# A change to a kernel

A Trainium2 kernel in raw Bass. Each change is traced through the code before it is run; then its result is given, and at the end why.

## The inputs

From the reference program:

~~~python
D_MODEL = 1024
BATCH = 1
SEQ = 128
DEPTH = 2
DEC_BATCH = 1
DEC_SEQ = 512
PAST_LEN = 128
GRID_W = 64
ROPE_BASE = 10000.0
EPS = 1e-6
Q_BLOCK = 128
H_M = 4
DK_M = 64
DV_M = 128
MLSTM_CHUNK = 64
F_BIAS = 3.0
H_A = 8
Q_RANK = 384
KV_RANK = 256
NOPE_A = 64
ROPE_A = 32
V_A = 64
H_D = 4
DK_D = 64
DV_D = 128
D_FF = 4 * D_MODEL
IN_SPLITS = (H_M * DK_M, H_M * DK_M, H_M * DV_M, H_M * DV_M, 4 * H_M,
             Q_RANK, KV_RANK, ROPE_A,
             H_D * 2 * DK_D, H_D * 2 * DK_D, H_D * DV_D,
             3 * D_MODEL)
IN_COLS = (2 * H_M * DK_M + 2 * H_M * DV_M + 4 * H_M + Q_RANK + KV_RANK + ROPE_A
           + 4 * H_D * DK_D + H_D * DV_D + 3 * D_MODEL)
kernel_name = "hybrid_mlstm_mla_diffattn_dit_step"
~~~

The reference program's inputs, by name, type and shape:

~~~text
x_prompt: float32 [1, 128, 1024]
x_sample: float32 [1, 512, 1024]
c: float32 [1, 1024]
cache_mla_ckv: float32 [1, 2, 128, 256]
cache_mla_krope: float32 [1, 2, 128, 32]
cache_diff_k: float32 [1, 2, 128, 4, 128]
cache_diff_v: float32 [1, 2, 128, 4, 128]
state_mlstm_C: float32 [1, 2, 2, 4, 64, 128]
state_mlstm_n: float32 [1, 2, 2, 4, 64]
state_mlstm_m: float32 [1, 2, 2, 4]
c_ctx: float32 [1024]
w_mod: float32 [2, 1024, 6144]
b_mod: float32 [2, 6144]
norm1_g: float32 [2, 1024]
w_in: float32 [2, 1024, 6832]
mlstm_gate_b: float32 [2, 16]
mlstm_norm_g: float32 [2, 512]
mla_q_norm_g: float32 [2, 384]
mla_w_q_up: float32 [2, 384, 768]
mla_kv_norm_g: float32 [2, 256]
mla_w_kv_up: float32 [2, 256, 1024]
diff_lambda: float32 [2, 4, 64]
diff_norm_g: float32 [2, 512]
w_br_mlstm: float32 [2, 512, 1024]
w_br_mla: float32 [2, 512, 1024]
w_br_diff: float32 [2, 512, 1024]
w_out: float32 [2, 1024, 1024]
norm2_g: float32 [2, 1024]
w_ff1: float32 [2, 1024, 4096]
w_ff2: float32 [2, 4096, 1024]
final_norm_g: float32 [1024]
~~~

## The kernel

This version passes the check below. Parts that the changes do not touch are left out, as marked.

~~~python
import math
from contextlib import ExitStack
import numpy as np
import concourse.bass as bass
from concourse import mybir
D = 1024
CTX, LAT, PAST = 128, 512, 128
DEPTH = 2
T = CTX + LAT
TK = T + PAST
HALF = T // 2
P = 128
KD = D // P
H_M, DK_M, DV_M = 4, 64, 128
H_A, NOPE, ROPE, V_A = 8, 64, 32, 64
Q_RANK, KV_RANK = 384, 256
KQ, KKV = Q_RANK // P, KV_RANK // P
H_D, DK_D, DV_D = 4, 64, 128
# ... lines 19 to 22 left out
UNITS = 2 * H_M
ROWS = 32 + H_M
BLK = 1024
MOD_BLOCKS = 6 * D * KD // BLK
# ... lines 27 to 33 stand in the diff
    DENSE += _n
BLOCKS = MOD_BLOCKS + DENSE
RAW, SPLIT = 4, 2
# ... lines 37 to 43 stand in the diff
    for _ in range(_n):
# ... lines 45 to 47 left out
USE_STAGES = [("norm1", 1), ("mv", 2), ("mg", 1), ("mq", 2), ("mk", 2), ("mo", 4),
# ... lines 49 to 55 stand in the diff
    FIRST_USE[_name] = USES
# ... lines 57 to 64 left out
FIRST_SQ, SQUARES = {}, 0
for _name, _n in SQ_STAGES:
    FIRST_SQ[_name] = SQUARES
# ... lines 68 to 72 left out
NORMS = {"norm1": 0, "mn": 1, "qn": 5, "kn": 6, "dn": 7, "norm2": 11}
# ... lines 74 to 76 left out
    at, out = 0, {}
# ... lines 78 to 92 left out
def trunk(nc, xT, condT, consts, small_d, past_d, w_d, yT, o_ckv, o_kr, o_dk, o_dv, o_C, o_n, o_m):
# ... lines 94 to 96 left out
    with ctx:
        base = [(nc.sbuf_base + 63) // 64 * 64]
        def at(name, shape, offset, dt=f32):
            return nc.alloc_sbuf_tensor_at(name, shape, dt, offset=offset)
# ... lines 101 to 104 left out
        def sem(name):
            return ctx.enter_context(nc.semaphore(name))
# ... lines 107 to 112 left out
        num_sb = at("num_sb", [P, UNITS, T], y_at)
# ... lines 114 to 116 left out
        mod = sb("mod", [P, 48, 2])
        scale1, scale2 = sb("scale1", [P, KD, 2]), sb("scale2", [P, KD, 2])
# ... lines 119 to 121 left out
        sq = sb("sq", [P, 2, T])
        t1, t2 = sb("t1", [P, T]), sq[:, 1, :]
        stage = sb("stage", [P, 2, T])
        A0 = base[0]
        qm, km = at("qm", [P, 2, T], A0), at("km", [P, 2, T], A0 + 5120)
        vm = at("vm", [P, 5, 512], A0 + 10240)
# ... lines 128 to 134 stand in the diff
        c_new, n_new = at("c_new", [DK_M, UNITS, DV_M], A0 + 62720), at("n_new", [DK_M, UNITS], A0 + 66816)
        q_a, o_a = at("q_a", [96, H_A, T], A0), at("o_a", [P, 4, T], A0)
        k_a = at("k_a", [96, H_A, TK], A0 + 20480)
        qn_hi, qn_lo = at("qn_hi", [P, KQ, T], A0 + 20480, f32r), at("qn_lo", [P, KQ, T], A0 + 28160, f32r)
        acq = at("acq", [P, KQ, T], A0 + 35840)
        oa_hi, oa_lo = at("oa_hi", [P, 4, T], A0 + 20480, f32r), at("oa_lo", [P, 4, T], A0 + 30720, f32r)
        v_a, ckv = at("v_a", [P, 6, 512], A0 + 45056), at("ckv", [P, KKV, TK], A0 + 45056)
# ... lines 142 to 145 left out
        v_d = at("v_d", [P, 6, 512], A0 + 22528)
# ... lines 147 to 150 left out
        big = [ctx.enter_context(nc.psum_tensor(f"big{b}", [P, 2, 512], f32)) for b in range(2)]
        two = ctx.enter_context(nc.psum_tensor("two", [P, 2, 512], f32))
        last_two = ctx.enter_context(nc.psum_tensor("last_two", [P, 2, 512], f32))
        one = [last_two[:, b, :] for b in range(2)]
        def c_(name, rows_=slice(0, P)):
            return cst[rows_, CONST[name][0]:CONST[name][1]]
        def s_(name, rows_=slice(0, P)):
            return small[rows_, SMALL[name][0]:SMALL[name][1]]
        ones, ident = c_("ones"), c_("ident")
# ... lines 160 to 167 left out
        raw_loaded = [sem(f"raw_loaded{i}") for i in range(RAW)]
        mod_block_used = sem("mod_block_used")
        split_ready, block_used = sem("split_ready"), sem("block_used")
        ready, free = [sem("ready_a"), sem("ready_b")], [sem("free_a"), sem("free_b")]
# ... lines 172 to 177 stand in the diff
        head_sum, head_sum_free = sem("head_sum"), sem("head_sum_free")
        sq_ready, sq_used = sem("sq_ready"), sem("sq_used")
        rs_ready, rs_used = sem("rs_ready"), sem("rs_used")
        whole, hi_done, lo_done = sem("whole"), sem("hi_done"), sem("lo_done")
        src_ready = sem("src_ready")
# ... lines 183 to 186 left out
        arg_ready, e_ready, a_ready, a_used = sem("arg_ready"), sem("e_ready"), sem("a_ready"), sem("a_used")
        num_ready, num_copied = sem("num_ready"), sem("num_copied")
# ... lines 189 to 194 left out
        qnope_copied, v_copied = sem("qnope_copied"), sem("v_copied")
# ... lines 196 to 200 left out
        kr_stored, diff_stored = sem("kr_stored"), sem("diff_stored")
# ... lines 202 to 204 left out
        def wait_free(pe, l, i, more=0):
            pe.wait_ge(free[i % 2], l * (USES // 2) + more + i // 2 + 1)
        def wait_ready(e, l, i, more=0):
            e.wait_ge(ready[i % 2], l * (USES // 2) + more + i // 2 + 1)
# ... lines 209 to 215 left out
        LATE = 4
# ... lines 217 to 276 left out
        def _(pe):
# ... lines 278 to 303 left out
            def project_tokens(l, first_use, first_block, arrived=None):
                wait_free(pe, l, first_use)
                wait_free(pe, l, first_use + 1)
                outs = [big[0][:, 0, :], big[0][:, 1, :], big[1][:, 0, :], big[1][:, 1, :], two[:, 0, :]]
                for b in range(4):
                    block_start(l, first_block + b)
                    slot = (first_block + b) % SPLIT
                    if arrived is not None:
                        pe.wait_ge(lo_done, arrived(2 * b + 1))
                    for t in range(5):
                        for kk in range(2):
                            k = 2 * b + kk
                            wh, wl = w_hi[:, slot, 512 * kk:512 * kk + 512], w_lo[:, slot, 512 * kk:512 * kk + 512]
                            ah, al = act_hi[:, k, P * t:P * t + P], act_lo[:, k, P * t:P * t + P]
                            first = mm(outs[t], ah, wh, start=k == 0, stop=False)
                            if t == 0 and kk == 0 and first_block + b:
                                first.then_inc(block_used, 1)
                            mm(outs[t], al, wh, start=False, stop=False)
# ... lines 322 to 338 stand in the diff
                    pe.wait_ge(sq_ready, l * SQUARES + FIRST_SQ[name] + h + 1)
                    if h >= 2:
                        pe.wait_ge(head_sum_free, l * 8 + n - 1)
                    for a in range(2):
                        last = mm((two, last_two)[h % 2][:, a, 0:HALF], ones, sq[:, h % 2, a * HALF:(a + 1) * HALF],
                                  start=True, stop=True)
                    last.then_inc(head_sum, 1)
            def mod_rows(l, c, out):
                for q in range(4):
                    place = PLACES["mod"][4 * c + q]
                    pe.wait_ge(raw_loaded[place % RAW], l * (16 * BLOCKS // RAW) + 16 * (place // RAW + 1))
                    for kk in range(2):
                        for half in range(2):
                            r = 32 * (2 * half + kk)
                            a = 512 * kk + 256 * half
                            last = mm(out[r:r + 32, :], cond[:, 2 * q + kk, :], raw[:, place % RAW, a:a + 256],
# ... lines 355 to 360 stand in the diff
                for j in range(4):
# ... lines 362 to 368 stand in the diff
                for p in range(4):
                    u, b = FIRST_USE[name] + 4 * p, FIRST_BLOCK[name] + 3 * p
                    for g in range(2):
                        if head_norm and p == 0:
                            head_sums(l, head_norm, (2 * g, 2 * g + 1))
                        project(l, u + g, b + g, 1, KD, act_hi, act_lo)
                    project(l, u + 2, b + 2, 2, 4, o_hi, o_lo,
                            arrived=(lambda k: l * SPLITS + FIRST_SPLIT[split_name] + k + 1) if p == 0 else None)
# ... lines 377 to 422 left out
            pe.wait_ge(cst_loaded, 32)
# ... lines 424 to 445 stand in the diff
                    mm(two[:, 1, ROWS * t:ROWS * t + ROWS], rows[0][:, P * t:P * t + P], ident[0:ROWS, 0:ROWS],
                       start=True, stop=True)
                for j in range(2):
                    last = mm(two[:, 0, P * j:P * j + P], km[:, j, 0:CTX], ident, start=True, stop=True)
                last.then_inc(colsT_ready, 1)
# ... lines 451 to 462 left out
                def m_scores(i):
# ... lines 464 to 470 left out
                    mm(t[:, 0, 0:q1 - q0], km[par:par + 64, pair, s0:s0 + P], qm[par:par + 64, pair, q0:q1],
                       start=True, stop=True).then_inc(ready[b], 1)
                def m_values(i):
                    u, j = divmod(i, 5)
                    d, h, par, pair, row = unit(u)
# ... lines 476 to 482 stand in the diff
                    q0, q1 = span(u, j)
                    pe.wait_ge(a_ready, l * 40 + i + 1)
# ... lines 485 to 490 stand in the diff
                    else:
                        mm(one[0][:, q0 - CTX:q1 - CTX], v, A, start=False, stop=j == 3)
                        mm(big[0][0:ROWS, 1, q0 - CTX:q1 - CTX], den_sel[:, u, :], A, start=False,
                           stop=u == UNITS - 1 and j == 3).then_inc(a_used, 1)
                broadcast(0)
                m_scores(0)
                for i in range(40):
# ... lines 498 to 512 stand in the diff
                    mm(two[0:DK_M, u // 4, P * (u % 4):P * (u % 4) + P], kw[:, u, :], vm[:, 0, P * h:P * h + P],
                       start=True, stop=True)
                    last = mm(one[1][0:DK_M, u:u + 1], kw[:, u, :], ones[:, 0:1], start=True, stop=True)
                last.then_inc(state_ready, 1)
# ... lines 517 to 540 left out
                for i in range(3):
# ... lines 542 to 544 left out
                    for tt in range(2):
                        t = 2 * i + tt
                        for kk in range(KKV):
# ... lines 548 to 553 left out
                            last = mm(ps[:, tt, :], ah, wl, start=False, stop=kk == KKV - 1)
                    last.then_inc(ready[b], 1)
                pe.wait_ge(roped, l * 11 + 3)
                pe.wait_ge(kn_copied, l + 1)
                pe.wait_ge(v_copied, l * 2 + 1)
# ... lines 559 to 567 stand in the diff
                attend(l, "da", 2, 40, 8, lambda h, m: q_d[64 * m:64 * m + 64, h, :],
                       lambda h, m: k_d[64 * m:64 * m + 64, h, :],
                       lambda h, c: v_d[:, c, P * h:P * h + P], H_D, prob_d, probT_d)
                pe.wait_ge(o_copied, l * 24 + 24)
# ... lines 572 to 578 stand in the diff
                    project(l, FIRST_USE["ff"] + 8, FIRST_BLOCK["ff"] + 8, 8, KD, ff_hi, ff_lo,
# ... lines 580 to 590 stand in the diff
                    if sources_wait is not None:
                        act.wait_ge(src_ready, sources_wait(k))
                    if k >= 2:
                        act.wait_ge(sq_used, l * SQ_USED + FIRST_SQ_USED[first_sq] + k - 1)
                    f(sq[:, k % 2, :], ap, ACT.Square).then_inc(sq_ready, 1)
            def inverse_root(l, use, norm, n):
                t, b, _ = buf(use)
                act.wait_ge(rs_used, l * N_NORMS + norm + 1)
                wait_ready(act, l, use)
                f(two_parts(rs[:, :]), halves(t), ACT.Ln, bias=eps, scale=1.0 / n).then_inc(free[b], 1)
                act.drain()
                f(rs[:, :], rs[:, :], ACT.Exp, scale=-0.5).then_inc(rs_ready, 1)
# ... lines 603 to 623 left out
            def merge(l, name, first_gate):
                for m in range(8):
                    use = FIRST_USE[name] + 4 * (m // 2) + m % 2
                    wait_ready(act, l, use)
                    act.wait_ge(y_done, l * 24 + first_gate + m + 1)
                    t, b, _ = buf(use)
                    f(two_parts(stage[:, m % 2, :]), halves(t), ACT.Tanh, scale=0.5).then_inc(free[b], 1)
                    act.drain().then_inc(gate_ready, 1)
# ... lines 632 to 670 left out
            with act.Fori(0, DEPTH) as l:
# ... lines 672 to 674 left out
                f(lam_tmp[:, 0:2], lam_tmp[:, 0:2], ACT.Exp).then_inc(lam_exps, 1)
                def keep_row(c, src):
# ... lines 677 to 686 stand in the diff
                f(vm[:, 0:2, :], big[0][:, :, :], ACT.Copy).then_inc(free[0], 1)
                f(vm[:, 2:4, :], big[1][:, :, :], ACT.Copy).then_inc(free[1], 1)
                f(vm[:, 4, :], two[:, 0, :], ACT.Copy).then_inc(vm_ready, 1)
# ... lines 690 to 695 left out
                for name, n, dst, s in (("mq", 2, qm, DK_M ** -0.5), ("mk", 2, km, 1.0)):
                    for m in range(n):
                        wait_ready(act, l, FIRST_USE[name] + m)
                        t, b, _ = buf(FIRST_USE[name] + m)
                        f(two_parts(dst[:, m, :]), halves(t), ACT.Copy, scale=s).then_inc(free[b], 1)
                act.drain().then_inc(qk_ready, 1)
                for m in range(4):
# ... lines 703 to 709 stand in the diff
                act.dma_start(o_m[l, H_M:UNITS, :], rows[1][32:32 + H_M, 0:1]).then_inc(state_stored, 16)
                act.wait_ge(colsT_ready, l + 1)
                f(acol[:, :, :], two[:, 1, 0:5 * ROWS].rearrange("p (t r) -> p t r", r=ROWS), ACT.Copy)
                f(ktok[:, :], two[:, 0, 0:256], ACT.Copy)
# ... lines 714 to 745 stand in the diff
                f(n_new[:, :], one[1][0:DK_M, 0:UNITS], ACT.Copy).then_inc(state_copied, 1)
# ... lines 747 to 749 left out
                for k in range(KQ):
                    wait_ready(act, l, FIRST_USE["acq"] + k)
                    t, b, _ = buf(FIRST_USE["acq"] + k)
                    f(two_parts(acq[:, k, :]), halves(t), ACT.Copy).then_inc(free[b], 1)
                head_norms(l, "mn", num_sb, om_hi, lambda h: stage[:, h % 2, :], "om")
                act.wait_ge(lo_done, l * SPLITS + FIRST_SPLIT["om"] + 4)
                merge(l, "merge_m", 0)
                act.wait_ge(y_done, l * 24 + 8 + 2)
# ... lines 758 to 764 stand in the diff
                    wait_ready(act, l, FIRST_USE["ckv"] + k)
# ... lines 766 to 772 stand in the diff
                act.dma_start(o_ckv[l], ckv[:, :, 0:CTX]).then_inc(ckv_stored, 16)
                scale = (NOPE + ROPE) ** -0.5
# ... lines 775 to 809 left out
                merge(l, "merge_a", 8)
                act.wait_ge(y_done, l * 24 + 16 + 2)
# ... lines 812 to 824 stand in the diff
                    act.wait_ge(roped, l * 11 + 3 + max(m - 1, 0))
                    t, b, _ = buf(use)
                    f(two_parts(stage[:, m % 2, :]), halves(t), ACT.Copy, scale=DK_D ** -0.5 if m < 4 else 1.0)\
                        .then_inc(free[b], 1)
# ... lines 829 to 842 stand in the diff
                        last = f(act_hi[:, k, a:b], y[:, k, a:b], ACT.Identity, bias=mod[:, 24 + k, g:g + 1])
                    last.then_inc(hi_done, 1)
                with act.Fori(0, FF_CHUNKS) as c:
# ... lines 846 to 852 left out
                    def round_ff(m):
                        act.wait_ge(whole, l * SPLITS + c * 8 + (FIRST_SPLIT["ff"] + m + 1))
                        f(ff_hi[:, m, :], stage[:, m % 2, :], ACT.Copy).then_inc(hi_done, 1)
                    relu(0)
                    for m in range(8):
                        if m + 1 < 8:
# ... lines 859 to 865 stand in the diff
            v = nc.vector
# ... lines 867 to 872 stand in the diff
                    dve.wait_ge(gate_ready, l * 24 + gate + 1)
                    wait_ready(dve, l, use)
                    t, b, _ = buf(use)
                    dst = y[:, m, :] if first else t1[:, :]
                    v.scalar_tensor_tensor(two_parts(dst), two_parts(stage[:, m % 2, :]), 1.0, halves(t), ALU.add,
                                           ALU.mult).then_inc(free[b], 1)
                    dve.drain()
                    if first:
                        dve.drain().then_inc(y_done, 1)
                    else:
                        v.tensor_tensor(y[:, m, :], y[:, m, :], t1[:, :], ALU.add).then_inc(y_done, 1)
                        dve.drain()
# ... lines 885 to 942 left out
            with dve.Fori(0, DEPTH) as l:
# ... lines 944 to 955 left out
                v.tensor_scalar(g_diff, s_("ng_d"), s_("lam_init")[:, 1:2], None, ALU.mult)
                def keep_mod(a, z, src, scale, j, g):
# ... lines 958 to 966 stand in the diff
                dve.drain().then_inc(rs_used, 1)
                dve.wait_ge(row_free, l * MOD_CHUNKS + 2 + MOD_A // 4)
                keep_mod(0, 2 * KD, one[0][:, 0:4 * KD], scale1, 1, "n1")
                for k in range(KD + 1):
                    if k < KD:
                        for g, a, b in GROUPS:
                            last = v.tensor_scalar(stage[:, k % 2, a:b], y[:, k, a:b], scale1[:, k, g:g + 1],
# ... lines 974 to 1007 left out
                dve.wait_ge(colsT_copied, l + 1)
# ... lines 1009 to 1014 stand in the diff
                    if j == 0:
                        dve.wait_ge(bc_copied, l * UNITS + u + 1)
                        dve.wait_ge(w_inter_ready, l * UNITS + u + 1)
                        v.tensor_tensor(qw[par:par + 64, :], qw[par:par + 64, :], qm[par:par + 64, pair, CTX:T],
                                        ALU.mult).then_inc(qw_ready, 1)
# ... lines 1020 to 1036 stand in the diff
                    _, h, _, _, _ = unit(u)
                    use = FIRST_USE["ms"] + i
                    t, b, _ = buf(use)
                    n = CTX if j == LATE else (LAT - P * j if u < H_M else P * (j + 1))
                    wait_ready(dve, l, use)
                    dve.wait_ge(e_ready, l * 40 + i + 1)
                    if i >= 2:
                        pu, pj = divmod(i - 2, 5)
                        if pj == LATE:
                            dve.wait_ge(num_ready, l * UNITS + pu + 1)
                        else:
                            dve.wait_ge(a_used, l * (4 * UNITS) + 4 * pu + pj + 1)
                    v.tensor_tensor(abuf[:, i % 2, 0:n], ebuf[:, i % 2, 0:n], t[:, 0, 0:n], ALU.mult)\
                        .then_inc(free[b], 1)
                    if j == LATE:
                        last_col = CTX - 1 if u < H_M else 0
                        v.tensor_scalar(kw[:, u, :], ktok[:, DK_M * h:DK_M * h + DK_M],
                                        ebuf[:, i % 2, last_col:last_col + 1], None, ALU.mult).then_inc(kw_ready, 1)
                    dve.drain().then_inc(a_ready, 1)
# ... lines 1056 to 1071 stand in the diff
                v.tensor_scalar(rows[2][:, 0:CTX], big[1][0:ROWS, 1, 0:CTX], -1.0, None, ALU.mult)
# ... lines 1073 to 1075 left out
                dve.drain().then_inc(den_read, 1)
# ... lines 1077 to 1083 stand in the diff
                        wait_ready(dve, l, use)
                        t, b, _ = buf(use)
                        v.tensor_tensor(two_parts(num_sb[:, u, :]), two_parts(num_sb[:, u, :]), halves(t), ALU.mult)\
                            .then_inc(free[b], 1)
# ... lines 1088 to 1185 left out
                def add_to_x(l, use, m, gate, more=0):
                    wait_ready(dve, l, use, more)
                    t, b, _ = buf(use)
                    for n, (g, h, a, z) in enumerate(PARTS):
                        o = h * HALF
                        last = v.scalar_tensor_tensor(x[:, m, o + a:o + z], t[:, h, a:z],
                                                      mod[:, 8 * gate + m, g:g + 1], x[:, m, o + a:o + z],
                                                      ALU.mult, ALU.add)
                    return last.then_inc(free[b], 1)
                for m in range(KD):
                    add_to_x(l, FIRST_USE["wout"] + m, m, 2)
                    dve.drain().then_inc(src_ready, 1)
# ... lines 1198 to 1203 stand in the diff
                        v.tensor_tensor(y[:, k, :], y[:, k, :], rs[:, :], ALU.mult).then_inc(whole, 1)
                    if k:
                        dve.wait_ge(hi_done, l * SPLITS + FIRST_SPLIT["h2"] + k)
                        for g, a, b in GROUPS:
                            last = v.scalar_tensor_tensor(act_lo[:, k - 1, a:b], y[:, k - 1, a:b],
                                                          mod[:, 23 + k, g:g + 1],
                                                          act_hi[:, k - 1, a:b].bitcast(f32), ALU.add, ALU.subtract)
# ... lines 1211 to 1216 stand in the diff
                            dve.wait_ge(relu_ready, l * 32 + c * 8 + (m + 1))
# ... lines 1218 to 1223 left out
                            dve.drain()
# ... lines 1225 to 1230 stand in the diff
                    .then_inc(y_final, 1)
def _tiles(w, k0=None):
    kk, n = w.shape
    return w.reshape(kk // P, P, n // P, P).transpose(2, 1, 0, 3)
def _wide(w):
    kk, n = w.shape
    return w.reshape(kk // 256, 2, P, n // 512, 512).transpose(3, 0, 2, 1, 4).reshape(-1, P, BLK)
def _pairs(tiles):
    m, _, k, _ = tiles.shape
    s = tiles.transpose(0, 2, 1, 3).reshape(m * k // 8, 8, P, P)
    return s.transpose(0, 2, 1, 3).reshape(-1, P, BLK)
# ... lines 1242 to 1244 left out
def _blocks(i, l):
    w = i["w_in"][l]
    cut = np.cumsum([256, 256, 512, 512, 16, 384, 256, 32, 512, 512, 512])
    mq, mk, mv, mo, mg, acq, ckv, kr, dq, dk, dv, gates = np.split(w, cut, axis=1)
# ... lines 1249 to 1254 left out
    qn, qr = qu[:, :, :NOPE].reshape(Q_RANK, -1), qu[:, :, NOPE:].reshape(Q_RANK, -1)
# ... lines 1256 to 1258 left out
    kn, kv = ku[:, :, :NOPE].reshape(KV_RANK, -1), ku[:, :, NOPE:].reshape(KV_RANK, -1)
    def merge(g, br):
        gt, bt = _pairs(_tiles(gates[:, D * g:D * g + D])), _pairs(_tiles(br))
        return [b for p in range(4) for b in (gt[2 * p], gt[2 * p + 1], bt[p])]
# ... lines 1263 to 1269 stand in the diff
    kinds = {"mod": _wide(i["w_mod"][l]),
# ... lines 1271 to 1283 left out
    m0 = i["state_mlstm_m"][0, l]
# ... lines 1285 to 1295 left out
        d, h, par, pair, row = unit(u)
# ... lines 1297 to 1362 left out
    ckv = r["out_ckv"].transpose(0, 3, 2, 1).reshape(1, DEPTH, CTX, KV_RANK)
    kr = r["out_kr"].transpose(0, 2, 1)[None]
    dk = r["out_dk"].transpose(0, 3, 2, 1).reshape(1, DEPTH, CTX, H_D, 2 * DK_D)
    dv = r["out_dv"].reshape(1, DEPTH, CTX, H_D, DV_D)
# ... lines 1367 to 1370 left out
~~~

## The check

Each version is built for the chip and then run in the instruction-level simulator with its race detector on. The run must end, and the outputs must be finite and agree with the reference within bounds. A version can fail by a data race, a semaphore race, a deadlock, NaN or inf, wrong values, a read of memory that it has not written, or a refusal by the build. The simulator fills memory that was never written with NaN and refuses most reads of bytes that still belong to an earlier tile. The race detector takes semaphore waits and drains, with what follows from them, as order. Queue order serves between TensorE's matmuls and transposes, except in the row-tile case below; on another engine it does not order a compute instruction's write after an earlier compute instruction's read, whatever the distance. It also counts as data races, when nothing orders them, two engines on one PSUM bank and 32-partition quadrant, reads included; two matmuls from different row tiles of one tiling mode into one bank and quadrant; and two Pool instructions in which different Q7 cores both read or both write the same 16 partitions, the cores being counted from each operand's start partition. A wait on an engine's compute instruction covers its earlier compute instructions. Most reads of SBUF or PSUM bytes last written under another tensor's name are refused, padding included.

## Change 1, to the kernel above

~~~diff
--- before.py
+++ after.py
@@ -27,7 +27,7 @@
 MOD_CHUNKS = 6 * D // 512
 FF_CHUNKS = 4
 STAGES = [("mv", 4), ("mg", 1), ("mq", 2), ("mk", 2), ("mo", 4), ("acq", 3), ("merge_m", 12), ("ckv", 2), ("qup", 3), ("kr", 1), ("kvn", 1), ("kvv", 1), ("merge_a", 12),
-          ("dv", 4), ("dq", 4), ("dk", 4), ("merge_d", 12), ("wout", 8), ("ff", 64)]
+          ("dq", 4), ("dk", 4), ("dv", 4), ("merge_d", 12), ("wout", 8), ("ff", 64)]
 FIRST_BLOCK, DENSE = {}, 0
 for _name, _n in STAGES:
     FIRST_BLOCK[_name] = DENSE
@@ -37,7 +37,8 @@
 assert BLOCKS % RAW == 0 and DENSE % SPLIT == 0
 MOD_A, DENSE_A = 16, FIRST_BLOCK["acq"]
 RUNS = [("mod", MOD_A - 4), ("dense", SPLIT), ("mod", 4), ("dense", DENSE_A - SPLIT),
-        ("mod", MOD_BLOCKS - MOD_A), ("dense", DENSE - DENSE_A)]
+        ("mod", MOD_BLOCKS - MOD_A - 8), ("dense", FIRST_BLOCK["ff"] + 1 - DENSE_A), ("mod", 8),
+        ("dense", DENSE - FIRST_BLOCK["ff"] - 1)]
 PLACES = {"mod": [], "dense": []}
 ORDER = []
 for _kind, _n in RUNS:
@@ -49,7 +50,7 @@
               ("ms", UNITS * 5), ("acq", KQ), ("mr", UNITS), ("merge_m", 16),
               ("qn", 1), ("ckv", KKV), ("kn", 1), ("qup", 8), ("kr", 1), ("kvn", 4), ("kvv", 3),
               ("ma", H_A * 5), ("merge_a", 16),
-              ("dv", 2), ("dq", 4), ("dk", 4), ("da", H_D * 10), ("merge_d", 16),
+              ("dq", 4), ("dk", 4), ("dv", 2), ("da", H_D * 10), ("merge_d", 16),
               ("wout", 8), ("norm2", 1), ("ff", 64)]
 FIRST_USE, USES = {}, 0
 for _name, _n in USE_STAGES:
@@ -128,7 +129,8 @@
         om_hi, om_lo = at("om_hi", [P, 4, T], A0, f32r), at("om_lo", [P, 4, T], A0 + 10240, f32r)
         mo_th = at("mo_th", [P, 4, T], A0 + 20480)
         ebuf, abuf = at("ebuf", [P, 2, 512], A0 + 30720), at("abuf", [P, 2, 512], A0 + 34816)
-        nMbc, qw = at("nMbc", [P, T], A0 + 38912), at("qw", [P, 512], A0 + 41472)
+        nMbc = [at("nMbc0", [P, T], A0 + 38912), at("nMbc1", [P, T], A0 + 69632)]
+        qw = at("qw", [P, 512], A0 + 41472)
         rows = [at(f"row{i}", [ROWS, T], A0 + 43520 + 2560 * i) for i in range(6)]
         acol = at("acol", [P, 5, ROWS], A0 + 58880)
         ktok, kw = at("ktok", [P, 256], A0 + 59648), at("kw", [P, UNITS, DK_M], A0 + 60672)
@@ -172,6 +174,7 @@
         x_loaded, cst_loaded, small_loaded = sem("x_loaded"), sem("cst_loaded"), sem("small_loaded")
         layer_open, started = sem("layer_open"), sem("started")
         cond_done = sem("cond_done")
+        gather_done = sem("gather_done")
         row_ready, row_copied, row_free = sem("row_ready"), sem("row_copied"), sem("row_free")
         silu_done, mod_kept = sem("silu_done"), sem("mod_kept")
         den_read = sem("den_read")
@@ -322,17 +325,22 @@
                             last = mm(outs[t], ah, wl, start=False, stop=k == KD - 1)
                         if b == 3 and t in (1, 4):
                             last.then_inc(ready[t // 4], 1)
-            def sums(l, use, first_sq, n, per_layer=SQUARES, off=0):
+            def sums(l, use, first_sq, n, gathered=None, off=0):
                 wait_free(pe, l, use, off)
-                for k in range(n):
-                    sum_step(l, use, first_sq, n, k)
-            def sum_step(l, use, first_sq, n, k):
                 t, b, _ = buf(use)
-                pe.wait_ge(sq_ready, l * SQUARES + first_sq + k + 1)
-                for h in range(2):
-                    last = mm(t[:, h, 0:HALF], ones, sq[:, k % 2, h * HALF:(h + 1) * HALF],
-                              start=k == 0, stop=k == n - 1)
-                last.then_inc(ready[b] if k == n - 1 else sq_used, 1)
+                for k in range(n) if gathered is None else (0, n - 1):
+                    src = sq[:, k % 2, :]
+                    if gathered is not None and k == 0:
+                        src = t1
+                        pe.wait_ge(gather_done, l * 2 + gathered)
+                    else:
+                        pe.wait_ge(sq_ready, l * SQUARES + first_sq + k + 1)
+                    for h in range(2):
+                        last = mm(t[:, h, 0:HALF], ones, src[:, h * HALF:(h + 1) * HALF], start=k == 0, stop=k == n - 1)
+                    if k == n - 1:
+                        last.then_inc(ready[b], 1)
+                    elif gathered is None:
+                        last.then_inc(sq_used, 1)
             def head_sums(l, name, heads):
                 for h in heads:
                     n = HEAD_NORMS[name] + h
@@ -355,6 +363,8 @@
                                       start=q == 0, stop=q == 3)
                             if c + q + kk + half == 0:
                                 last.then_inc(block_used, 1)
+                            if 0 < c < MOD_A // 4 and q + kk + half == 0:
+                                last.then_inc(mod_block_used, 1)
                     last.then_inc(row_ready if q == 3 else mod_block_used, 1)
             def mod_fold(l, c, out):
                 pe.wait_ge(row_copied, l * MOD_CHUNKS + c + 1)
@@ -362,7 +372,7 @@
                     half = j // 2
                     last = mm(out[:, 2 * j:2 * j + 2], mod_row[:, c % 2, P * (j % 2):P * (j % 2) + P],
                               fold_sel[:, 2 * half:2 * half + 2], start=True, stop=True)
-                    if j == 0:
+                    if j == 0 and c >= MOD_A // 4 - 1:
                         last.then_inc(mod_block_used, 1)
                 last.then_inc(row_free, 1)
             def merge(l, name, o_hi, o_lo, split_name, head_norm=None):
@@ -424,22 +434,19 @@
             pe.wait_ge(started, 1)
             with pe.Fori(0, DEPTH) as l:
                 pe.wait_ge(silu_done, 1)
-                wait_free(pe, l, FIRST_USE["norm1"])
                 for c in range(MOD_A // 4 + 1):
                     if c < MOD_A // 4:
                         mod_rows(l, c, two[:, c % 2, 0:256])
                     if c:
                         mod_fold(l, c - 1, one[0][:, 8 * c - 8:8 * c])
-                        for k in (2 * c - 2, 2 * c - 1):
-                            sum_step(l, FIRST_USE["norm1"], FIRST_SQ["norm1"], KD, k)
+                    if c == 2:
+                        sums(l, FIRST_USE["norm1"], FIRST_SQ["norm1"], KD, 1)
                 def h_arrived(k):
                     return l * SPLITS + FIRST_SPLIT["h1"] + k + 1
                 project_tokens(l, FIRST_USE["mv"], FIRST_BLOCK["mv"], h_arrived)
                 for name, n in (("mg", 1), ("mq", 2), ("mk", 2), ("mo", 4)):
                     project(l, FIRST_USE[name], FIRST_BLOCK[name], n, KD, act_hi, act_lo)
                 pe.wait_ge(vm_ready, l + 1)
-                mod_rows(l, 4, two[:, 0, 0:256])
-                mod_fold(l, 4, one[1][:, 256:264])
                 pe.wait_ge(qk_ready, l + 1)
                 pe.wait_ge(rows_ready, l + 1)
                 for t in range(5):
@@ -476,7 +483,7 @@
                     if j == 0:
                         pe.wait_ge(qw_ready, l * UNITS + u + 1)
                         if u:
-                            pe.wait_ge(num_copied, l * UNITS + u)
+                            pe.wait_ge(num_copied, l * 2 * UNITS + 2 * u - 1)
                         mm(one[0][:, :], C0[par:par + 64, 2 * d + pair, :], qw[par:par + 64, :], start=True, stop=False)
                         mm(big[0][0:ROWS, 1, :], n0[par:par + 64, 2 * d + pair, :], qw[par:par + 64, :],
                            start=u == 0, stop=False)
@@ -485,6 +492,8 @@
                     A = abuf[:, i % 2, 0:q1 - q0]
                     v = vm[:, 0 if j == LATE else j + 1, P * h:P * h + P]
                     if j == LATE:
+                        if u:
+                            pe.wait_ge(num_copied, l * 2 * UNITS + 2 * u)
                         mm(one[1][:, 0:CTX], v, A, start=True, stop=True)
                         mm(big[1][0:ROWS, 1, 0:CTX], den_sel[:, u, :], A, start=u == 0, stop=u == UNITS - 1)\
                             .then_inc(num_ready, 1)
@@ -498,15 +507,18 @@
                     if i + 1 < 40:
                         m_scores(i + 1)
                     u = i // 5
-                    if i % 5 == 1 and u + 1 < UNITS:
+                    if i % 5 == 1 and u < 6:
                         pe.wait_ge(bc_copied, l * UNITS + u + 1)
-                        mod_rows(l, 5 + u, two[:, 0, 0:256])
+                        mod_rows(l, 4 + u, two[:, 0, 0:256])
+                    if i % 5 == 3 and u < 6:
+                        if u:
+                            pe.wait_ge(num_copied, l * 2 * UNITS + 2 * u)
+                        mod_fold(l, 4 + u, one[1][:, 256 + 8 * u:264 + 8 * u])
                     if i % 5 == 3 and u + 1 < UNITS:
-                        mod_fold(l, 5 + u, one[1][:, 264 + 8 * u:272 + 8 * u])
                         broadcast(u + 1)
                     m_values(i)
                 pe.wait_ge(kw_ready, l * UNITS + UNITS)
-                pe.wait_ge(num_copied, l * UNITS + UNITS)
+                pe.wait_ge(num_copied, l * 2 * UNITS + 2 * UNITS)
                 pe.wait_ge(mod_kept, l + 1)
                 for u in range(UNITS):
                     _, h, _, _, _ = unit(u)
@@ -559,9 +571,9 @@
                 attend(l, "ma", 1, 0, 0, lambda h, m: q_a[:, h, :], lambda h, m: k_a[:, h, :],
                        lambda h, c: v_a[:, c, V_A * h:V_A * h + V_A], H_A, prob_a, probT_a)
                 merge(l, "merge_a", oa_hi, oa_lo, "oa")
-                project_tokens(l, FIRST_USE["dv"], FIRST_BLOCK["dv"])
                 project(l, FIRST_USE["dq"], FIRST_BLOCK["dq"], 4, KD, act_hi, act_lo)
                 project(l, FIRST_USE["dk"], FIRST_BLOCK["dk"], 4, KD, act_hi, act_lo)
+                project_tokens(l, FIRST_USE["dv"], FIRST_BLOCK["dv"])
                 pe.wait_ge(roped, l * 11 + 11)
                 pe.wait_ge(v_copied, l * 2 + 2)
                 pe.wait_ge(past_loaded, l * 64 + 64)
@@ -572,7 +584,11 @@
                 merge(l, "merge_d", od_hi, od_lo, "od", "dn")
                 project(l, FIRST_USE["wout"], FIRST_BLOCK["wout"], 8, KD, act_hi, act_lo,
                         arrived=lambda k: l * SPLITS + FIRST_SPLIT["y"] + k + 1)
-                sums(l, FIRST_USE["norm2"], FIRST_SQ["norm2"], KD)
+                mod_rows(l, MOD_CHUNKS - 2, two[:, 0, 0:256])
+                sums(l, FIRST_USE["norm2"], FIRST_SQ["norm2"], KD, 2)
+                mod_fold(l, MOD_CHUNKS - 2, one[0][:, 0:8])
+                mod_rows(l, MOD_CHUNKS - 1, two[:, 1, 0:256])
+                mod_fold(l, MOD_CHUNKS - 1, one[0][:, 8:16])
                 with pe.Fori(0, FF_CHUNKS) as c:
                     project(l, FIRST_USE["ff"], FIRST_BLOCK["ff"], 8, KD, act_hi, act_lo,
                             arrived=lambda k: l * SPLITS + (FIRST_SPLIT["h2"] + k + 1), more_b=c * 16, more_u=c * 8)
@@ -580,11 +596,11 @@
                             arrived=lambda k: l * SPLITS + c * 8 + (FIRST_SPLIT["ff"] + k + 1),
                             more_b=c * 16, more_u=c * 8)
             pe.wait_ge(layer_open, DEPTH + 1)
-            sums(DEPTH, 0, 0, KD)
+            sums(DEPTH, 0, 0, KD, 1)
         @block.scalar
         def _(act):
             f = nc.scalar.activation
-            def squares(l, first_sq, first_src, tiles, sources_wait=True, only=None):
+            def squares(l, first_sq, tiles, sources_wait=True, only=None):
                 for k, ap in enumerate(tiles):
                     if only is not None and k not in only:
                         continue
@@ -677,10 +693,14 @@
                     act.wait_ge(row_ready, l * MOD_CHUNKS + c + 1)
                     act.wait_ge(row_free, l * MOD_CHUNKS + c + 1)
                     f(mod_row[:, c % 2, :], src, ACT.Copy).then_inc(row_copied, 1)
-                for c in range(MOD_A // 4):
-                    squares(l, FIRST_SQ["norm1"], 0, [x[:, k, :] for k in range(KD)], None, (2 * c, 2 * c + 1))
+                x_tiles = [x[:, k, :] for k in range(KD)]
+                squares(l, FIRST_SQ["norm1"], x_tiles, None, range(0, 5))
+                keep_row(0, two[:, 0, 0:256])
+                squares(l, FIRST_SQ["norm1"], x_tiles, None, range(5, KD))
+                keep_row(1, two[:, 1, 0:256])
+                inverse_root(l, FIRST_USE["norm1"], NORMS["norm1"], D)
+                for c in (2, 3):
                     keep_row(c, two[:, c % 2, 0:256])
-                inverse_root(l, FIRST_USE["norm1"], NORMS["norm1"], D)
                 round_tiles(l, "h1", [(act_hi[:, k, :], stage[:, k % 2, :]) for k in range(KD)])
                 wait_ready(act, l, FIRST_USE["mv"])
                 wait_ready(act, l, FIRST_USE["mv"] + 1)
@@ -703,7 +723,6 @@
                     wait_ready(act, l, FIRST_USE["mo"] + m)
                     t, b, _ = buf(FIRST_USE["mo"] + m)
                     f(two_parts(mo_th[:, m, :]), halves(t), ACT.Tanh, scale=0.5).then_inc(free[b], 1)
-                keep_row(4, two[:, 0, 0:256])
                 act.wait_ge(rows_ready, l + 1)
                 f(rows[5][:, :], rows[1][:, :], ACT.Exp, scale=-1.0).then_inc(expm_ready, 1)
                 act.dma_start(o_m[l, 0:H_M, :], rows[1][0:H_M, CTX - 1:CTX]).then_inc(state_stored, 16)
@@ -714,32 +733,38 @@
                 act.drain().then_inc(colsT_copied, 1)
                 def unit_start(u):
                     _, h, par, pair, _ = unit(u)
+                    bc = nMbc[u % 2]
                     act.wait_ge(bc_ready, l * UNITS + u + 1)
-                    if u:
-                        act.wait_ge(arg_ready, l * 40 + 5 * u)
-                    f(nMbc[:, CTX:T], two[:, 0, :], ACT.Copy)
-                    f(nMbc[:, 0:CTX], two[:, 1, 0:CTX], ACT.Copy)
+                    if u >= 2:
+                        act.wait_ge(arg_ready, l * 40 + 5 * (u - 1))
+                    f(bc[:, CTX:T], two[:, 0, :], ACT.Copy)
+                    f(bc[:, 0:CTX], two[:, 1, 0:CTX], ACT.Copy)
                     act.drain().then_inc(bc_copied, 1)
                     if u:
-                        act.wait_ge(num_ready, l * UNITS + u)
-                    f(qw[par:par + 64, :], nMbc[par:par + 64, CTX:T], ACT.Exp, bias=s_("m0")[par:par + 64, u:u + 1])\
+                        act.wait_ge(a_used, l * (4 * UNITS) + 4 * (u - 1) + 1)
+                    f(qw[par:par + 64, :], bc[par:par + 64, CTX:T], ACT.Exp, bias=s_("m0")[par:par + 64, u:u + 1])\
                         .then_inc(w_inter_ready, 1)
-                def unit_end(u):
+                def keep_latent(u):
+                    act.wait_ge(a_used, l * (4 * UNITS) + 4 * u + 4)
+                    f(num_sb[:, u, CTX:T], one[0][:, :], ACT.Copy).then_inc(num_copied, 1)
+                def keep_context(u):
                     act.wait_ge(num_ready, l * UNITS + u + 1)
-                    f(num_sb[:, u, CTX:T], one[0][:, :], ACT.Copy)
                     f(num_sb[:, u, 0:CTX], one[1][:, 0:CTX], ACT.Copy).then_inc(num_copied, 1)
+                unit_start(0)
                 for i in range(40):
                     u, j = divmod(i, 5)
-                    if j == 0:
-                        if u:
-                            unit_end(u - 1)
-                        unit_start(u)
-                    if j == 2 and u + 1 < UNITS:
-                        keep_row(5 + u, two[:, 0, 0:256])
+                    if j == LATE and u + 1 < UNITS:
+                        unit_start(u + 1)
+                    if j == 2 and u < 6:
+                        keep_row(4 + u, two[:, 0, 0:256])
                     act.wait_ge(arg_ready, l * 40 + i + 1)
                     n = CTX if j == LATE else (LAT - P * j if u < H_M else P * (j + 1))
                     f(ebuf[:, i % 2, 0:n], ebuf[:, i % 2, 0:n], ACT.Exp).then_inc(e_ready, 1)
-                unit_end(UNITS - 1)
+                    if j == 0 and u:
+                        keep_context(u - 1)
+                    if j == LATE:
+                        keep_latent(u)
+                keep_context(UNITS - 1)
                 act.wait_ge(state_ready, l + 1)
                 f(c_new[:, 0:4, :], two[0:DK_M, 0, :].rearrange("p (u e) -> p u e", e=DV_M), ACT.Copy)
                 f(c_new[:, 4:8, :], two[0:DK_M, 1, :].rearrange("p (u e) -> p u e", e=DV_M), ACT.Copy)
@@ -758,7 +783,7 @@
                 act.wait_ge(state_stored, l * 64 + 64)
                 act.dma_start(ckv[:, :, T:TK], past_d[l, :, PAST_C["ckv"][0]:PAST_C["ckv"][1]]
                               .rearrange("p (k t) -> p k t", t=PAST)).then_inc(past_loaded, 16)
-                squares(l, FIRST_SQ["qn"], 0, [acq[:, k, :] for k in range(KQ)], None)
+                squares(l, FIRST_SQ["qn"], [acq[:, k, :] for k in range(KQ)], None)
                 inverse_root(l, FIRST_USE["qn"], NORMS["qn"], Q_RANK)
                 round_tiles(l, "q", [(qn_hi[:, k, :], acq[:, k, :]) for k in range(KQ)])
                 for k in range(KKV):
@@ -766,7 +791,7 @@
                     t, b, _ = buf(FIRST_USE["ckv"] + k)
                     f(two_parts(ckv[:, k, 0:T]), halves(t), ACT.Copy).then_inc(free[b], 1)
                 act.drain()
-                squares(l, FIRST_SQ["kn"], 0, [ckv[:, k, 0:T] for k in range(KKV)], None)
+                squares(l, FIRST_SQ["kn"], [ckv[:, k, 0:T] for k in range(KKV)], None)
                 inverse_root(l, FIRST_USE["kn"], NORMS["kn"], KV_RANK)
                 act.wait_ge(past_loaded, l * 64 + 16)
                 round_tiles(l, "kv", [(ckv_hi[:, k, :], ckv[:, k, :]) for k in range(KKV)])
@@ -812,13 +837,6 @@
                 act.dma_start(v_d[:, 5, :], past_d[l, :, PAST_C["dv"][0]:PAST_C["dv"][1]]).then_inc(past_loaded, 16)
                 act.dma_start(k_d[:, :, T:TK], past_d[l, :, PAST_C["dk"][0]:PAST_C["dk"][1]]
                               .rearrange("p (k t) -> p k t", t=PAST)).then_inc(past_loaded, 16)
-                wait_ready(act, l, FIRST_USE["dv"])
-                wait_ready(act, l, FIRST_USE["dv"] + 1)
-                f(v_d[:, 0:2, :], big[0][:, :, :], ACT.Copy).then_inc(free[0], 1)
-                f(v_d[:, 2:4, :], big[1][:, :, :], ACT.Copy).then_inc(free[1], 1)
-                f(v_d[:, 4, :], two[:, 0, :], ACT.Copy)
-                act.drain().then_inc(v_copied, 1)
-                act.dma_start(o_dv[l], v_d[:, 0, :]).then_inc(diff_stored, 16)
                 for m in range(8):
                     use = FIRST_USE["dq"] + m
                     wait_ready(act, l, use)
@@ -829,14 +847,23 @@
                     act.drain().then_inc(raw_kept, 1)
                 act.wait_ge(roped, l * 11 + 11)
                 act.dma_start(o_dk[l], k_d[:, :, 0:CTX]).then_inc(diff_stored, 16)
+                wait_ready(act, l, FIRST_USE["dv"])
+                wait_ready(act, l, FIRST_USE["dv"] + 1)
+                f(v_d[:, 0:2, :], big[0][:, :, :], ACT.Copy).then_inc(free[0], 1)
+                f(v_d[:, 2:4, :], big[1][:, :, :], ACT.Copy).then_inc(free[1], 1)
+                f(v_d[:, 4, :], two[:, 0, :], ACT.Copy)
+                act.drain().then_inc(v_copied, 1)
+                act.dma_start(o_dv[l], v_d[:, 0, :]).then_inc(diff_stored, 16)
                 attend(l, "da", 2, 40, H_D, prob_d, probT_d, 40)
                 act.wait_ge(diff_stored, l * 32 + 32)
                 head_norms(l, "dn", q_d, od_hi, lambda h: q_d[:, h, :], "od")
                 merge(l, "merge_d", 16)
                 round_tiles(l, "y", [(act_hi[:, k, :], y[:, k, :]) for k in range(KD)], scale=0.5)
-                squares(l, FIRST_SQ["norm2"], 0, [x[:, k, :] for k in range(KD)],
+                squares(l, FIRST_SQ["norm2"], [x[:, k, :] for k in range(KD)],
                         lambda k: l * 16 + 8 + k + 1)
+                keep_row(MOD_CHUNKS - 2, two[:, 0, 0:256])
                 inverse_root(l, FIRST_USE["norm2"], NORMS["norm2"], D)
+                keep_row(MOD_CHUNKS - 1, two[:, 1, 0:256])
                 for k in range(KD):
                     act.wait_ge(whole, l * SPLITS + FIRST_SPLIT["h2"] + k + 1)
                     for g, a, b in GROUPS:
@@ -859,7 +886,7 @@
                             relu(m + 1)
                         round_ff(m)
             act.wait_ge(layer_open, DEPTH + 1)
-            squares(DEPTH, 0, 0, [x[:, k, :] for k in range(KD)], None)
+            squares(DEPTH, 0, [x[:, k, :] for k in range(KD)], None)
             inverse_root(DEPTH, 0, 0, D)
         @block.vector
         def _(dve):
@@ -867,6 +894,14 @@
             def remainder(l, name, k, lo, src, hi, more=0):
                 dve.wait_ge(hi_done, l * SPLITS + more + (FIRST_SPLIT[name] + k + 1))
                 v.tensor_tensor(lo, src, hi.bitcast(f32), ALU.subtract).then_inc(lo_done, 1)
+            def gather(l, first_sq, k):
+                if 0 < k < KD - 1:
+                    dve.wait_ge(sq_ready, l * SQUARES + first_sq + k + 1)
+                    v.tensor_tensor(t1[:, :], sq[:, 0, :] if k == 1 else t1[:, :], sq[:, k % 2, :], ALU.add)\
+                        .then_inc(sq_used, 2 if k == 1 else 1)
+                    dve.drain()
+                    if k == KD - 2:
+                        dve.drain().then_inc(gather_done, 1)
             def merge(l, name, first_gate, first):
                 for m in range(8):
                     gate, use = first_gate + m, FIRST_USE[name] + 4 * (m // 2) + 2 + m % 2
@@ -958,9 +993,13 @@
                     v.tensor_tensor(mod[:, a:z, :], src.rearrange("p (j g) -> p j g", g=2),
                                            s_("bmod")[:, a:z].unsqueeze(2).to_broadcast([P, z - a, 2]), ALU.add)
                     dve.drain()
+                    if scale is None:
+                        return
                     v.scalar_tensor_tensor(scale[:, :, :], mod[:, 8 * j:8 * j + 8, :], 1.0,
                                            s_(g).unsqueeze(2).to_broadcast([P, KD, 2]), ALU.add, ALU.mult)
                     dve.drain()
+                for k in range(KD):
+                    gather(l, FIRST_SQ["norm1"], k)
                 dve.wait_ge(rs_ready, l * N_NORMS + NORMS["norm1"] + 1)
                 for k in range(KD):
                     v.tensor_tensor(y[:, k, :], x[:, k, :], rs[:, :], ALU.mult)
@@ -1009,6 +1048,7 @@
                 def argument(i):
                     u, j = divmod(i, 5)
                     _, h, par, pair, row = unit(u)
+                    bc = nMbc[u % 2]
                     if i >= 2:
                         dve.wait_ge(e_ready, l * 40 + i - 1)
                     mask = c_("mask_f") if u < H_M else c_("mask_b")
@@ -1020,17 +1060,17 @@
                     s = acol[:, 0 if j == LATE else j + 1, row:row + 1]
                     e = ebuf[:, i % 2, :]
                     if j == LATE:
-                        v.scalar_tensor_tensor(e[:, 0:P], nMbc[:, 0:CTX], s, mask, ALU.add, ALU.min)
+                        v.scalar_tensor_tensor(e[:, 0:P], bc[:, 0:CTX], s, mask, ALU.add, ALU.min)
                     else:
                         q0 = CTX + P * j
                         if u < H_M:
-                            v.scalar_tensor_tensor(e[:, 0:P], nMbc[:, q0:q0 + P], s, mask, ALU.add, ALU.min)
+                            v.scalar_tensor_tensor(e[:, 0:P], bc[:, q0:q0 + P], s, mask, ALU.add, ALU.min)
                             if j < 3:
-                                v.tensor_scalar(e[:, P:T - q0], nMbc[:, q0 + P:T], s, 0.0, ALU.add, ALU.min)
+                                v.tensor_scalar(e[:, P:T - q0], bc[:, q0 + P:T], s, 0.0, ALU.add, ALU.min)
                         else:
-                            v.scalar_tensor_tensor(e[:, P * j:P * j + P], nMbc[:, q0:q0 + P], s, mask, ALU.add, ALU.min)
+                            v.scalar_tensor_tensor(e[:, P * j:P * j + P], bc[:, q0:q0 + P], s, mask, ALU.add, ALU.min)
                             if j:
-                                v.tensor_scalar(e[:, 0:P * j], nMbc[:, CTX:q0], s, 0.0, ALU.add, ALU.min)
+                                v.tensor_scalar(e[:, 0:P * j], bc[:, CTX:q0], s, 0.0, ALU.add, ALU.min)
                     dve.drain().then_inc(arg_ready, 1)
                 def product(i):
                     u, j = divmod(i, 5)
@@ -1056,16 +1096,13 @@
                 argument(0)
                 for i in range(40):
                     if i == 36:
-                        dve.wait_ge(row_free, l * MOD_CHUNKS + 2 + MOD_CHUNKS)
-                        keep_mod(2 * KD, 6 * KD, one[1][:, 256:256 + 8 * KD], scale2, 4, "n2")
+                        dve.wait_ge(row_free, l * MOD_CHUNKS + MOD_CHUNKS)
+                        dve.wait_ge(num_copied, l * 2 * UNITS + 2 * UNITS - 2)
+                        keep_mod(2 * KD, 5 * KD, one[1][:, 256:256 + 6 * KD], scale2, 4, "n2")
                         dve.drain().then_inc(mod_kept, 1)
-                    if i % 5 != 4 and i + 1 < 40:
+                    if i + 1 < 40:
                         argument(i + 1)
-                        product(i)
-                    else:
-                        product(i)
-                        if i + 1 < 40:
-                            argument(i + 1)
+                    product(i)
                 dve.wait_ge(num_ready, l * UNITS + UNITS)
                 dve.wait_ge(expm_ready, l + 1)
                 v.tensor_scalar(rows[2][:, CTX:T], big[0][0:ROWS, 1, :], -1.0, None, ALU.mult)
@@ -1077,7 +1114,7 @@
                 v.tensor_tensor(rows[2][:, :], rows[2][:, :], rows[5][:, :], ALU.max)
                 dve.drain()
                 v.reciprocal(rows[2][:, :], rows[2][:, :]).then_inc(rden_ready, 1)
-                dve.wait_ge(num_copied, l * UNITS + UNITS)
+                dve.wait_ge(num_copied, l * 2 * UNITS + 2 * UNITS)
                 for h in range(H_M):
                     for d in range(2):
                         u, use = h + H_M * d, FIRST_USE["mr"] + 2 * h + d
@@ -1198,6 +1235,7 @@
                     for g, a, b in GROUPS:
                         v.tensor_scalar(y[:, m, a:b], x[:, m, a:b], scale2[:, m, g:g + 1], None, ALU.mult)
                     dve.drain()
+                    gather(l, FIRST_SQ["norm2"], m - 1)
                 dve.wait_ge(rs_ready, l * N_NORMS + NORMS["norm2"] + 1)
                 for k in range(KD + 1):
                     if k < KD:
@@ -1211,6 +1249,8 @@
                         last.then_inc(lo_done, 1)
                     dve.drain()
                 v.memset(cols[:, 31:32], 0.0).then_inc(rs_used, 1)
+                dve.wait_ge(row_free, l * MOD_CHUNKS + 2 + MOD_CHUNKS)
+                keep_mod(5 * KD, 6 * KD, one[0][:, 0:16], None, 0, None)
                 with dve.Fori(0, FF_CHUNKS) as c:
                     for m in range(9):
                         if m < 8:
@@ -1225,6 +1265,8 @@
                     for m in range(8):
                         add_to_x(l, FIRST_USE["ff"] + 8 + m, m, 5, c * 8)
                 dve.drain().then_inc(layer_open, 1)
+            for k in range(KD):
+                gather(DEPTH, 0, k)
             dve.wait_ge(rs_ready, DEPTH * N_NORMS + 1)
             for k in range(KD):
                 v.scalar_tensor_tensor(x[:, k, :], x[:, k, :], s_("fin")[:, k:k + 1], rs[:, :], ALU.mult, ALU.mult)\
@@ -1263,7 +1305,7 @@
     f1, f2 = _pairs(_tiles(i["w_ff1"][l])), i["w_ff2"][l]
     out = [_wide(mv)] + [_pairs(_tiles(a)) for a in (mgp, mq, mk, mo, acq)] + [merge(0, i["w_br_mlstm"][l])]
     out += [_pairs(_tiles(a)) for a in (ckv, qall, krp, kn)] + [_wide(kv)]
-    out += [merge(1, i["w_br_mla"][l]), _wide(dv), _pairs(_tiles(dq)), _pairs(_tiles(dk))]
+    out += [merge(1, i["w_br_mla"][l]), _pairs(_tiles(dq)), _pairs(_tiles(dk)), _wide(dv)]
     out += [merge(2, i["w_br_diff"][l]), _pairs(_tiles(i["w_out"][l]))]
     for c in range(FF_CHUNKS):
         out += [f1[8 * c:8 * c + 8], _pairs(_tiles(f2[D * c:D * c + D]))]
~~~

### Trace

1. The diff, hunk by hunk.
- STAGES, RUNS, USE_STAGES, `_blocks`: dv goes after dq and dk. The mod runs become 12, 4, 24 and 8 blocks, the 8 after dense block ff+0.
- `nMbc` becomes two tensors, the second at A0+69632.
- New semaphore `gather_done`. `sums` reads `t1` and `sq[:, 1, :]` when gathered.
- `mod_rows` and `mod_fold`: `mod_block_used` increments move.
- PE prologue: `sums` moves to c == 2, and chunk 4 leaves it.
- mLSTM: chunks 4..9 in units 0..5, `num_copied` counts two per unit, and `unit_start` comes earlier.
- PE and Act: dv after dk; chunks 10 and 11 around norm2.
- DVE: `gather`; `keep_mod` split at 5·KD; `argument(i+1)` always before `product(i)`.

2. Block order. MOD_BLOCKS is 48 and 12+4+24+8 = 48; the dense runs sum to DENSE. Does the ring stall near ff? Let ff+0 be at place X. Its split needs block ff-2 used, which the first matmul of wout's last block reports. Mod places X+1..X+8 follow; X+4 needs X split, X+5 needs the first quarter of chunk 10 used. ff+1 at X+9 needs X+5. PE uses chunks 10 and 11 before ff, so nothing waits backwards. The loader's own waits are left out.

3. `mod_block_used`. Chunk 0 gives 3 (q = 0..2), and chunk 1's first matmul gives the fourth. Chunks 1 and 2 close the same way. Chunk 3 closes by `if j == 0 and c >= MOD_A // 4 - 1`, as do chunks 4..11. That is 4 per chunk. Matmuls complete in program order, as the Trainium skill's TensorE page states, so the next chunk's first matmul proves the last block read. Place 15 needs place 11 (chunk 2, q = 3), reported by chunk 3's first matmul, which needs only place 14, and that needs place 10. No cycle.

4. `gather`. k = 1 waits for two squares, writes `sq0+sq1` to `t1` and adds 2; k = 2..6 add 1 each: 7, equal to the old n-1. Act's k = 2 and 3 need 1 and 2, met by k = 1's read of both slots. k = 4 needs 3 (slot 0 read by gather 2); k = 7 needs 6 (slot 1 read by gather 5). After gather 6, `gather_done` rises; PE multiplies `t1` with start and `sq[:, 1]` with stop. All eight tiles count once. Each in-place add has a drain.

5. Can increments of `sq_used` from DVE and PE meet one wait? DVE's seventh precedes `gather_done`, then PE's `ready`, then Act's `inverse_root`; qn's squares follow. The kn increments likewise precede norm2. The values 2l+1, 2l+2 and 2·DEPTH+1 match the gathers. Is `t1` overwritten while PE reads it? DVE's next use of `t1` follows `dve.wait_ge(rs_ready, ...)`, which follows the matmuls. The increment of 2 is an open point: the Trainium skill's overview lists compute semaphores as incrementing by 1, and no printed line shows the builder's limit.

6. Prologue. PE runs rows 0, rows 1, fold 0, rows 2, fold 1, sums, rows 3, fold 2, fold 3. Rows 2 rewrites `two[:, 0]` after fold 0 waited for `row_copied` 1; rows 3 likewise after fold 1. Act copies 0 and 1 before `inverse_root`, then 2 and 3. DVE's gathers need only Act's squares. No cycle.

7. `num_copied`: latent(0) = 1, context(0) = 2, latent(1) = 3 and so on. PE's j = 0 waits for 2u-1, latent(u-1), before starting `one[0]`. LATE and fold wait for 2u, context(u-1), before touching `one[1]`. Act's latent read waits for `a_used` 4u+4, carried by the den matmul after the `one[0]` matmul. PE meanwhile writes `one[1]`, another bank. This closes.

8. Deadlock at a unit edge, u = 0. Act at i = 4 enters `unit_start(1)` and needs `bc_ready` 2. PE gives it in iteration 3 after scores 4 (product 2 freed the buffer) and fold 4 (row copied at Act i = 2). `a_used` 1 came from values 0. Act then needs `arg_ready` 5: DVE issued argument 4 before product 3. Exp 4 follows; latent(0) needs `a_used` 4, values 3, product 3, all available. DVE's argument 5 needs the new bc and `w_inter_ready`, already given. Product 4, values 4, `num_ready` 1 and context(0) at Act i = 5 follow. For u = 7 there is no next unit, and `keep_context(7)` closes the loop.

9. Does the removed `bc_copied` wait at u = 6 let broadcast(7) overwrite `two`? PE's values(30) waited for `qw_ready` 7, which DVE gives after `bc_copied` 7. Ordered.

10. nMbc slots. `unit_start(u)` waits for `arg_ready` 5(u-1): units up to u-2 are read. Act's own qw Exp of u-2 is followed by the drain in `unit_start(u-1)`. qw is rewritten after `a_used` 4(u-1)+1, later than both qw matmuls of u-1. ebuf: argument(i+1) overwrites the slot product(i-1) read, and product ends in a drain. nMbc1 ends at A0+72192, above n_new's end at 66848; other tenants there are left out.

11. `keep_mod` at i = 36: `row_free` 12 means 2+10 folds, chunks 0..9. Columns 256..303 are 24 tiles of 2, equal to 2·KD..5·KD. The wait for 14 puts context(6)'s read of the bank first; PE's next write to `one[1]`, values 39, needs product 39. No bank overlap.

12. Chunks 10 and 11. `two` and `last_two` were read by head norms, whose `od` remainders merge_d waited for. Act copies chunk 10, takes the root, copies chunk 11; PE does rows 10, sums, fold 10, rows 11, fold 11. No cycle. Sixteen columns fill tiles 40..47, first read by ff's `add_to_x`, after `keep_mod` drains. The DVE read of `one[0]` precedes the next layer's fold: ff chunk 1 already needs buffers DVE frees after it. In norm2, gather(m-1) runs after `src_ready` for tile m, so gathers 1..6 occur.

13. dv last. Eight uses move ahead, so dv keeps its parity and `big[0]`, `big[1]`. STAGES, PE order and `_blocks` agree. `v_copied` 2l+2 still precedes attention and covers `two[:, 0]`; `diff_stored` still gets two stores. The dk ropes wait on nothing printed from dv.

14. Weighing. No fault follows from the printed lines. The riskiest new access is DVE's `one[1]` read at i = 36, closed by the `num_copied` wait for 2·UNITS-2. What remains is the tenancy at A0+69632 and the increment of 2. The forecast is a pass.

Verdict before the run: it passes the check (chance of passing: 80 in 100).

### Result

The version passed the check.

## Why change 1 passed

A near version failed with a data race:

~~~text
PsumBankConflict: PSUM bank conflict (core 0): DVE READ(last_two) and the earlier PE WRITE(last_two) both use PSUM bank 7, partitions 0-31, and nothing orders them: the earlier instruction is PE instruction #898 and engine DVE is only synchronized with PE instructions through #897.
Prior Instruction I-2316 :  PE Matmult wait:S[num_copied]>=R[PE_tmp_2313] out=[dt.float32@last_two_set+512:[[1024, 128], [1, 128]]] in=[dt.float32@abuf_76_set:[[1024, 128], [1, 128]], dt.float32@vm_71_set+256:[[2560, 128], [1, 128]]] start_tensor_calc=True stop_tensor_calc=True tile_size=(128, 128) tile_position=(0, 0) 
[cut]
~~~

From that version to this one:

~~~diff
--- before.py
+++ after.py
@@ -1098,4 +1098,5 @@
                     if i == 36:
                         dve.wait_ge(row_free, l * MOD_CHUNKS + MOD_CHUNKS)
+                        dve.wait_ge(num_copied, l * 2 * UNITS + 2 * UNITS - 2)
                         keep_mod(2 * KD, 5 * KD, one[1][:, 256:256 + 6 * KD], scale2, 4, "n2")
                         dve.drain().then_inc(mod_kept, 1)
~~~

The riskiest place is DVE's `keep_mod` read of `one[1][:, 256:256 + 6 * KD]` at i = 36, while PE still writes `one[1][:, 0:CTX]` at each LATE step. The columns are disjoint, but both lie in one PSUM bank. The deciding rule is in the check and the message, and the Trainium skill's PSUM page agrees: a TensorE write and a VectorE read of one bank and quadrant must be ordered, whatever the columns.

The near version lacked `dve.wait_ge(num_copied, l * 2 * UNITS + 2 * UNITS - 2)`. Its message names PE #898, a write to `last_two+512`, which is `one[1]`, waiting on `num_copied`. The operands `vm+256` (h = 2) and `abuf` slot 0 fit values(34), unit 6's LATE product. DVE was ordered only through #897, likely scores(35), which PE issues just before and which product(35) waits for. `row_free` covers only folds up to chunk 9, and DVE waits for `num_ready` 7 only in product(36), after the read.

The added line waits for 14 per layer, which is context(6). `keep_context(6)` itself waits for `num_ready` 7, so both values(34) and Act's read of the bank are over. The next PE write there, values(39), needs `a_ready` 40, which DVE gives later. Only Act increments `num_copied`, and context(6) needs nothing DVE does after the wait.

On a chip. No chip run of this version is shown, and a pass in the simulator leaves that open.

The trace in hindsight. The forecast was right. Step 11 decided it: it puts context(6)'s read before DVE's and values 39 after it, and step 7 supplies the count that makes 14 context(6). Step 11 could have added that context(6) also proves values(34) finished, the pair in the message. The result settles, for the build and simulator, the open points in steps 5 and 14: the `sq_used` increment of 2 and the tenancy at A0+69632. Step 2 rested on the omitted loader and on `project`, whose `block_used` line is left out; step 10 left other tenants at that offset open.

To carry over. When a change alters the waits ahead of a read of a PSUM bank, among matmuls still writing other columns of that bank, find the last write before it and the first after it, and check that a wait orders each; a wait on the producer of the columns read is not enough.
